# A change to a kernel

A Trainium2 kernel in raw Bass. Each change is traced through the code before it is run; then its result is given, and at the end why.

## The inputs

From the reference program:

~~~python
D_MODEL = 1024
BATCH = 1
SEQ = 512
DEPTH = 2
GRID_W = 64
D_GROUP = 256
N_GROUPS = 4
D_MIX = N_GROUPS * D_GROUP
HEAD_DIM = 64
CONV_A_WIDTH = 31
CONV_B_WIDTH = 3
SWA_Q_HEADS = D_GROUP // HEAD_DIM
SWA_KV_HEADS = 2
SWA_WINDOW = 128
SWA_BLOCK = 128
NA_HEADS = D_GROUP // HEAD_DIM
NA_KH_MAX = 8
NA_KW = 16
ROPE_THETA = 10000.0
EPS = 1e-6
NEG_INF = -1e30
SPLIT_SIZES = (
    D_GROUP, D_GROUP, D_GROUP,
    D_GROUP, D_GROUP, D_GROUP, D_GROUP,
    SWA_Q_HEADS * HEAD_DIM, SWA_KV_HEADS * HEAD_DIM,
    SWA_KV_HEADS * HEAD_DIM, D_GROUP,
    NA_HEADS * HEAD_DIM, NA_HEADS * HEAD_DIM,
    NA_HEADS * HEAD_DIM, D_GROUP,
)
D_IN = sum(SPLIT_SIZES)
POOL_GROUPS = 4
POOL_GROUP_DIM = D_MODEL // 16
POOL_WIDTH = POOL_GROUPS * POOL_GROUP_DIM
POOL_WINDOWS = (2, 4, 8, 16)
MLA_HEADS = 8
MLA_NOPE_DIM = D_MODEL // 16
MLA_ROPE_DIM = D_MODEL // 32
MLA_V_DIM = D_MODEL // 16
MLA_Q_RANK = 3 * D_MODEL // 8
MLA_KV_RANK = D_MODEL // 4
Q_BLOCK = 128
LRU_HEADS = 4
def setup_inputs(seed=0):
    out = dict(first_inputs(seed))
    for name, value in second_inputs(seed + 1).items():
        if name != "x":
            out[name + "_2"] = value
    return out
def setup_inputs(seed=0):
    import zlib
    import numpy as np
    out = dict(_drawn_inputs(seed))
    spreads = {}
    factors = {'conv_a_b': 4.096,
     'ln_a_g': 3.239,
     'ln_a_b': 8.0,
     'swa_sink': 8.0,
     'na_rpb': 8.0,
     'g_q_2': 8.0,
     'g_kv_2': 6.788,
     'b_lru_a_2': 48.336,
     'b_lru_x_2': 23.309,
     'b_gate_2': 8.0}
    for name, (base, spread) in spreads.items():
        noise = np.random.default_rng([zlib.crc32(name.encode()), seed]).standard_normal(out[name].shape)
        drawn = base * np.exp(spread * noise) if base else spread * noise
        out[name] = __import__('jax').numpy.asarray(drawn.astype(out[name].dtype))
    for name, factor in factors.items():
        out[name] = (out[name] * factor).astype(out[name].dtype)
    return out
~~~

## The kernel

This version passes the check below. Parts that the changes do not touch are left out, as marked.

~~~python
from contextlib import ExitStack
import numpy as np
import concourse.bass as bass
from concourse import mybir
F32 = mybir.dt.float32
F32R = mybir.dt.float32r
ALU = mybir.AluOpType
ACT = mybir.ActivationFunctionType
P = 128
S = 512
D = 1024
KT = D // P
# ... lines 13 to 41 left out
class Count:
    def __init__(self, sem, start, segments):
        self.sem, self.start, self.at_, off = sem, start, {}, 0
        for seg, reps, names in segments:
            for k, name in enumerate(names):
                assert (seg, name) not in self.at_, name
                self.at_[seg, name] = (off + k + 1, len(names))
            off += reps * len(names)
        self.total = off
        COUNTS.append(self)
    def at(self, l, name, seg="", i=0):
        k, step = self.at_[seg, name]
        return l * self.total + i * step + (self.start + k)
    def end(self):
        return self.start + DEPTH * self.total
class Own:
    def __init__(self, sem):
        self.sem, self.n, self.recent = sem, 0, []
# ... lines 60 to 70 left out
B1_UNITS = ["a0", "a1", "dq", "dk", "dv", "dz", "bc", "bx", "bb", "cq", "ck", "cz", "bz", "az", "o0", "o1", "o2", "o3"]
B1_CHUNKS = [n for u in B1_UNITS for n in (("av" + u[1], "au" + u[1]) if u in ("a0", "a1") else (u + "0", u + "1"))]
B1_COLS = {"dq": 2560, "dk": 2816, "dv": 3072, "dz": 3328, "bc": 1024, "bx": 1280,
           "cq": 1792, "ck": 2048, "cz": 2304, "bb": 768, "bz": 1536, "az": 512}
N_CONST = 3
LN_STEP = 7
STEPS = 8
FILL = {0: "dz0", 1: "dz1", 2: "bc0", 3: "bc1", 4: "bx0", 5: "bx1", 6: "bb0", 7: "bb1",
        8: "cz1", 9: "bz0", 10: "bz1", 12: "az0", 13: "az1", 14: "o00", 15: "o01"}
PARTS = {11: (("az0", 0, 5),), 12: (("az0", 5, 8), ("az1", 0, 2)), 13: (("az1", 2, 8),)}
LAST_Y = 5
# ... lines 82 to 88 stand in the diff
            out += [f"y{i - 1}"] * low + ["cq0", "cq1", "ck0", "ck1", "cv"]
        if i == 1:
            out.append("dv1")
# ... lines 92 to 98 stand in the diff
            out.append(f"y{i}")
    return out + [f"y{2 * STEPS - 1}"] * low
def filled(name):
    return [i for i, n in FILL.items() if n == name][0]
# ... lines 103 to 114 left out
def _build(nc, dram, ctx):
    def sem(name):
        return ctx.enter_context(nc.semaphore(name))
# ... lines 118 to 122 left out
    H = two("H", [P, KT, S])
    Y = two("Y", [P, KT, S])
    W_hi = sb("W_hi", [P, SLOTS, 2048], F32R)
    before = ExitStack()
# ... lines 127 to 129 left out
    PRE = sb("PRE", [P, 2, S])
# ... lines 131 to 142 left out
    banks = [ctx.enter_context(nc.psum_tensor(f"bank{i}", [P, S], F32)) for i in range(8)]
    G, SC, TB, OB, NB = banks[0:2], banks[2:4], banks[4:6], banks[6], banks[7]
# ... lines 145 to 162 left out
    b1 = Block()
    b1.done = Count(sem("proj_done1"), 1, [("", 1, B1_CHUNKS)])
# ... lines 165 to 171 stand in the diff
    b1.aux = Count(sem("act_aux1"), 0, [("", 1, ["av0", "av1", "dz0", "dz1", "bc0", "bc1", "cz0", "cz1", "bz0", "bz1",
                                                 "ln0", "ln1", "az0", "az1"])])
    steps = [str(i) for i in range(2 * STEPS)]
    b1.sc = Count(sem("scores1"), 0, [("", 1, steps)])
    b1.red = Count(sem("rowmax1"), 0, [("", 1, steps)])
    b1.ex = Count(sem("exp1"), 0, [("", 1, steps)])
    b1.pn = Count(sem("probs1"), 0, [("", 1, steps)])
    b1.tr = Count(sem("transposed1"), 0, [("", 1, steps)])
    b1.pv = Count(sem("attended1"), 1, [("", 1, steps)])
    norms1 = ["n", "mean", "var"]
    b1.acc = Count(sem("norm_acc1"), 0, [("", 1, norms1)])
    b1.ss = Count(sem("norm_sum1"), 0, [("", 1, norms1)])
    b1.ms = Count(sem("norm_mean1"), 0, [("", 1, ["n"])])
    b1.rt = Count(sem("norm_root1"), 0, [("", 1, ["n", "var"])])
    b1.dg = Count(sem("norm_diag1"), 0, [("", 1, ["n", "var"])])
    b1.bc = Count(sem("norm_spread1"), 0, [("", 1, ["n", "var"])])
    b1.vt = Count(sem("values_rows1"), 0, [("", 1, ["0", "1", "c"])])
    b1.vd = Count(sem("values_done1"), 0, [("", 1, ["0", "1", "c"])])
    b1.layer = Count(sem("layer1"), 1, [("", 1, ["end"])])
# ... lines 191 to 199 left out
    def last_pair(names):
        return [{"g12": "pl0", "g13": "pl1"}.get(name, name) for name in names]
# ... lines 202 to 213 left out
    b2.hi = Count(sem("split_hi2"), 0, sp)
    b2.lo = Count(sem("split_lo2"), 0, sp)
    qnames = [f"q{jj}{a}" for jj in range(2) for a in range(2)]
    b2.pre = Count(sem("pre2"), 0, [("", 1, ["l3", "l4", "kr"]),
# ... lines 218 to 223 left out
    b2.free = Count(sem("proj_free2"), 1, [("", 1, ["kv0", "kv1", "kr"] + pools[:2]), ("h0", 1, heads_free),
                                            ("h1", 1, last_pair(heads_free)),
                                            ("mid", 1, late + gates), ("m", 3, gates), ("out", 1, outs),
                                            ("f", 3, downs), ("f3", 1, downs)])
# ... lines 228 to 320 left out
    def slot_of(b, l, k):
        return unit(b, l, k) % SLOTS
# ... lines 323 to 411 left out
    def three(pe, out, pairs, skip=False, begun=False, more=False):
        n = len(pairs)
        for k, (lhs, rhs) in enumerate(pairs):
            for a, b in ((0, 0), (0, 1), (1, 0)):
                mm = pe.matmul(out, lhs[a], rhs[b], start=(not begun and k == 0 and a == 0 and b == 0),
                               stop=(not more and k == n - 1 and a == 1), skip_group_check=skip or begun or more)
        return mm
    def tiles(src):
        return lambda p, k: src[p][:, k, :]
    def chunk_pairs(s, c, src, kts=range(KT), at=0):
        return [([w_tile(p, s, at + k, c * P, P) for p in range(2)],
                 [src[p][:, kt, :] for p in range(2)]) for k, kt in enumerate(kts)]
    def by_tiles(pe, slot, src, ready, between={}, out=G):
# ... lines 425 to 436 left out
        count, at = ready or (b.acc, l)
# ... lines 438 to 466 left out
    def b1_bank(name):
        if name in ("o10", "o11"):
            return SC[int(name[2])]
        kind = TB if name in ("av1", "au1", "dv0", "dv1") else SC if name[:2] == "dq" else G
# ... lines 471 to 504 left out
    def _(pe):
# ... lines 506 to 510 left out
        def by_halves(out, b, l, k, pairs):
            n = unit(b, l, k) - EARLY
            pe.wait_ge(w_lo, low_at(n, True))
            three(pe, out[:, :], pairs[:4], more=True)
            pe.wait_ge(w_lo, low_at(n))
            return three(pe, out[:, :], pairs[4:], begun=True)
# ... lines 517 to 519 left out
        for l in range(DEPTH):
            RAW, NORMED = operands(l)
            def free_bank(n):
# ... lines 523 to 525 left out
                name = {"dk0": "av0", "dk1": "au0", "dv0": "av1", "dv1": "au1", "dz0": "dk0",
                        "dz1": "dk1", "o20": "o00", "o21": "o01"}.get(B1_CHUNKS[n], B1_CHUNKS[n - 2])
# ... lines 528 to 534 left out
            def chunk(name):
                n = B1_CHUNKS.index(name)
                k, c = divmod(n, 2)
                if c == 0:
                    begin_unit(1, l, k)
                free_bank(n)
                out = b1_bank(name)
# ... lines 542 to 549 stand in the diff
                else:
                    mm = three(pe, out[:, :], chunk_pairs(slot_of(1, l, k), c, RAW if name in ("av1", "au1") else NORMED))
                mm.then_inc(b1.done.sem, 1)
            def part(name, first, last):
# ... lines 554 to 559 left out
                pairs = chunk_pairs(slot_of(1, l, k), c, NORMED)[first:last]
                mm = three(pe, b1_bank(name)[:, :], pairs, begun=first > 0, more=last < KT)
                if last == KT:
                    mm.then_inc(b1.done.sem, 1)
            def scores(i):
# ... lines 565 to 570 left out
                for q in range(2):
# ... lines 572 to 574 left out
                    mm = three(pe, SC[q][:, lo:hi], [([AQ[p][r, tq, qb:qb + P] for p in range(2)],
# ... lines 576 to 602 left out
            def attend(i):
# ... lines 604 to 608 left out
                if i >= 1:
                    pe.wait_ge(b1.pre.sem, b1.pre.at(l, f"y{i - 1}"))
# ... lines 611 to 631 left out
            for mm in by_tiles(pe, slot_of(1, l, 0), RAW, first_tiles(0, "n"), dict(zip((2, 6), norms)) if l else {}):
                mm.then_inc(b1.done.sem, 1)
            if l:
                chunk("av1")
                chunk("au1")
            else:
                for mm in by_tiles(pe, slot_of(1, l, 1), RAW, first_tiles(1, ""), dict(zip((4, 6), norms)), out=TB):
                    mm.then_inc(b1.done.sem, 1)
            begin_unit(1, l, 2)
            for mm in by_tiles(pe, slot_of(1, l, 2), NORMED, first_tiles(2, "m"), out=SC):
# ... lines 642 to 644 left out
            chunk("dk0")
            chunk("dk1")
            chunk("dv0")
            scores(0)
            chunk("dv1")
            values(0)
            for i in range(2 * STEPS):
                if i == 1:
                    values(1)
                if i == STEPS:
                    for name in ("cq0", "cq1", "ck0", "ck1"):
                        chunk(name)
                    scores(i)
                    banded_values()
                    chunk("cz0")
                if i % STEPS < STEPS - 1:
                    scores(i + 1)
                transposes(i)
                for piece in PARTS.get(i, ()):
# ... lines 664 to 670 stand in the diff
                    for c in range(2):
# ... lines 672 to 685 stand in the diff
            three(pe, SC[0][:, :], third[LAST_Y:LAST_Y + 1], begun=True).then_inc(b1.done.sem, 1)
            for name in B1_CHUNKS[31:]:
                chunk(name)
        for l in range(DEPTH):
# ... lines 690 to 697 left out
            for mm in by_tiles(pe, slot_of(2, l, 0), H, latent_tile,
# ... lines 699 to 701 left out
            for n, name in enumerate(lats[2:] + pools[:2]):
# ... lines 703 to 705 left out
                elif name == "lr1":
# ... lines 707 to 709 left out
                pairs = chunk_pairs(slot_of(2, l, k), c, H)
                if c == 0:
                    by_halves(G[0], 2, l, k, pairs).then_inc(b2.done.sem, 1)
                else:
                    three(pe, G[1][:, :], pairs).then_inc(b2.done.sem, 1)
# ... lines 715 to 723 left out
            for j in range(2):
                pe.wait_ge(b2.lo.sem, b2.lo.at(l, "l2"))
                for jj in range(2):
                    uk = 4 + 3 * jj
                    ju = unit(2, l, uk) + 6 * j
                    slot = slot_of(2, l, uk)
# ... lines 730 to 732 left out
                    def q_chunk(a):
                        lhs = [([w_tile(p, slot, kt, a * P, P) for p in range(2)],
                                [lat(p, kt) for p in range(2)]) for kt in range(3)]
                        return three(pe, G[a][:, :], lhs)
# ... lines 737 to 739 left out
                    three(pe, SC[0][:, :], [([w_tile(p, slot, 3 + kt, 0, P) for p in range(2)],
# ... lines 741 to 745 left out
                    three(pe, NB[:, :], [([w_tile(p, slot, 3 + kt, P, P) for p in range(2)],
                                          [lat(p, 3 + kt) for p in range(2)]) for kt in range(2)]
                          ).then_inc(b2.done.sem, 1)
                    def scores(s):
# ... lines 750 to 754 left out
                        for q in range(2):
                            qb = (2 * half + q) * P
                            w = P * b2_reach(s)[q][1]
                            mm = three(pe, SC[q][:, 0:w], [([Q2[p][0:96, qb:qb + P] for p in range(2)],
# ... lines 759 to 767 left out
                    first = chunk_pairs(slot_of(2, l, uk + 1), 0, H)
                    three(pe, G[0][:, :], first[:5], more=True)
                    for s in range(4):
# ... lines 771 to 773 left out
                        if ahead:
                            bank(b2.free, f"q{jj}1")
                            second = chunk_pairs(slot_of(2, l, gk), 1, H)
                            three(pe, G[1][:, :], second[:ahead], more=True)
# ... lines 778 to 787 left out
                        if s == 0:
                            three(pe, G[0][:, :], first[5:], begun=True).then_inc(b2.done.sem, 1)
                        elif ahead:
                            three(pe, G[1][:, :], second[ahead:], begun=True).then_inc(b2.done.sem, 1)
                        else:
                            three(pe, G[s % 2][:, :], chunk_pairs(slot_of(2, l, gk), s % 2, H)).then_inc(b2.done.sem, 1)
# ... lines 794 to 797 left out
            def small(name, src, operand, out):
                pe.wait_ge(b2.lo.sem, b2.lo.at(l, *src))
                col = {"p": 0, "a": 2, "x": 4}[name[0]] + int(name[1])
                three(pe, out[:, :], [([w_tile(p, slot_of(2, l, 16), col, 0, P) for p in range(2)],
                                       [Y[p][:, operand, :] for p in range(2)])]).then_inc(b2.sm.sem, 1)
            def gate_chunks(k, bank_read, between=None):
                pairs = [chunk_pairs(slot_of(2, l, k), c, H) for c in range(2)]
                bank_read(0)
                by_halves(G[0], 2, l, k, pairs[0]).then_inc(b2.done.sem, 1)
                bank_read(1)
                if between:
                    three(pe, G[1][:, :], pairs[1][:4], more=True)
                    between()
                    three(pe, G[1][:, :], pairs[1][4:], begun=True).then_inc(b2.done.sem, 1)
                else:
                    three(pe, G[1][:, :], pairs[1]).then_inc(b2.done.sem, 1)
# ... lines 814 to 820 left out
            gate_chunks(17, lambda c: pe.wait_ge(b2.free.sem, b2.free.at(l, f"pl{c}", "h1")),
                        lambda: [small(f"p{c}", (f"pm{c}", "mid"), c, SC[c]) for c in range(2)])
            gate_chunks(18, lambda c: pe.wait_ge(b2.free.sem, b2.free.at(l, f"g1{2 + c}", "mid")))
            def branches(seg, i, k):
                slot, n = slot_of(2, l, k), unit(2, l, k) - EARLY
                for c in range(2):
                    pe.wait_ge(b2.brf.sem, b2.brf.at(l, str(c), seg, i) - 2)
                    pe.wait_ge(b2.aux.sem, b2.aux.at(l, "rx1", "mid"))
                    pool_, mla, lru = ((SC[0], TB[0], SC[1]), (TB[1], OB, NB))[c]
                    pe.wait_ge(w_lo, low_at(n, True))
                    three(pe, mla[:, :], chunk_pairs(slot, c, Y, (2, 3, 4, 5), 0))
                    pe.wait_ge(w_lo, low_at(n))
                    pe.wait_ge(b2.pre.sem, b2.pre.at(l, "py1", "mid"))
                    pe.wait_ge(b2.lo.sem, b2.lo.at(l, "py1", "mid"))
                    three(pe, lru[:, :], chunk_pairs(slot, c, Y, (6, 7), 4))
                    three(pe, pool_[:, :], chunk_pairs(slot, c, Y, (0, 1), 6)).then_inc(b2.br.sem, 1)
# ... lines 837 to 842 left out
            pe.wait_ge(b2.lo.sem, b2.lo.at(l, "b1", "m", 2))
# ... lines 844 to 846 left out
            pe.wait_ge(b2.lo.sem, b2.lo.at(l, "b1", "m3"))
            for c in range(2):
                three(pe, G[c][:, :], chunk_pairs(slot_of(2, l, 26), c, MRG)[6:], begun=True).then_inc(b2.done.sem, 1)
            for n in range(2, KT):
# ... lines 851 to 854 left out
                three(pe, G[c][:, :], chunk_pairs(slot_of(2, l, k), c, MRG)).then_inc(b2.done.sem, 1)
            def up(first, seg, i, bank_read):
                for n in range(KT):
# ... lines 858 to 863 left out
                    pairs = chunk_pairs(slot_of(2, l, first + n // 2), n % 2, H)
                    if seg == "f0" and n == 0:
                        three(pe, G[0][:, :], pairs[:KT - 1], more=True)
                        pe.wait_ge(b2.lo.sem, b2.lo.at(l, f"e{KT - 1}", "n2"))
                        three(pe, G[0][:, :], pairs[KT - 1:], begun=True).then_inc(b2.done.sem, 1)
                    else:
                        three(pe, G[n % 2][:, :], pairs).then_inc(b2.done.sem, 1)
                    if seg == "f0" and n == 0:
                        pe_sums(pe, b2, l, "e", (ACC2,))
            def down(first, seg, i, last_up):
                for n in range(KT):
# ... lines 875 to 880 left out
                    pairs = chunk_pairs(slot_of(2, l, first + n // 2), n % 2, Y)
                    if n == 0:
                        pe.wait_ge(b2.lo.sem, last_up(b2.lo, KT - 2))
                        three(pe, G[0][:, :], pairs[:KT - 1], more=True)
                        pe.wait_ge(b2.lo.sem, last_up(b2.lo, KT - 1))
                        three(pe, G[0][:, :], pairs[KT - 1:], begun=True).then_inc(b2.done.sem, 1)
                    else:
                        three(pe, G[n % 2][:, :], pairs).then_inc(b2.done.sem, 1)
# ... lines 889 to 899 left out
    def _(act):
# ... lines 901 to 918 left out
        def hi(b, l, name, out, in_, seg="", i=0, **more):
            act.wait_ge(*own.last(1))
            nc.scalar.activation(out, in_, ACT.Copy, **more).then_inc(b.hi.sem, own.event(b.hi, l, name, seg, i))
# ... lines 922 to 980 left out
        for l in range(DEPTH):
            RAW, NORMED = operands(l)
# ... lines 983 to 988 left out
            def chunk(name, begun=False, last=True):
                if not begun:
                    begin(name)
                n = B1_CHUNKS.index(name)
                kind, c, bank_ = name[:2], n % 2, b1_bank(name)
                if kind[0] == "o":
                    return
                act.wait_ge(b1.done.sem, b1.done.at(l, name))
                if kind in ("dq", "dk"):
                    hi(b1, l, name, from_columns((AQ if kind == "dq" else AK)[0][:, c, :]), in_rows(bank_[:, :]))
                elif kind == "dv":
                    act.wait_ge(*own.last(1))
                    nc.scalar.activation(from_columns(VT[:, c, 0:S]), in_rows(bank_[:, :]), ACT.Copy) \
                        .then_inc(act_step, own.step())
                    act.wait_ge(*own.last(1))
                    nc.scalar.activation(VT[:, c, S:S + HD].rearrange("p (c r) -> p r c", r=8),
                                         in_rows(bank_[:, :])[:, :, 0:8], ACT.Copy) \
                        .then_inc(act_step, own.step())
# ... lines 1007 to 1015 stand in the diff
                elif kind == "bc":
                    act.wait_ge(*own.last(1))
                    nc.scalar.activation(CB[:, c, :], bank_[:, :], ACT.Copy) \
                        .then_inc(b1.aux.sem, own.event(b1.aux, l, name))
                elif kind == "cq":
                    act.wait_ge(b1.pre.sem, b1.pre.at(l, name))
                    hi(b1, l, name, AQ[0][:, c, :], PRE[:, c, :])
                elif name == "ck0":
                    act.wait_ge(b1.pre.sem, b1.pre.at(l, name))
                    for g in range(2):
                        hi(b1, l, f"ck{g}", AK[0][:, g, :], PRE[:, 0, :], scale=MS[:, 640 + g:641 + g])
                elif name == "ck1":
                    act.wait_ge(b1.lo.sem, b1.lo.at(l, "cq1"))
                    act.wait_ge(*own.last(1))
                    nc.scalar.activation(PRE[:, 1, :], bank_[:, :], ACT.Copy) \
                        .then_inc(b1.vt.sem, own.event(b1.vt, l, "c"))
# ... lines 1032 to 1038 stand in the diff
            begin("av1")
            for k in range(KT):
                act.wait_ge(b1.pre.sem, b1.pre.at(l, f"m{k}"))
# ... lines 1042 to 1050 left out
            for name in ("dq0", "dq1", "dk0", "dk1"):
                chunk(name, begun=True)
            chunk("dv0")
# ... lines 1054 to 1066 left out
            chunk("dv1")
            values(0)
            for i in range(2 * STEPS):
                if i == STEPS:
                    for name in ("cq0", "cq1", "ck0", "ck1"):
                        chunk(name)
# ... lines 1073 to 1075 left out
                    chunk("cz0")
# ... lines 1077 to 1081 left out
                    hi(b1, l, f"pt{i}a", near(PT1[0], i), TB[i % 2][:, :])
                else:
                    hi(b1, l, f"pt{i}a", PT1[0][:, 0:2, :], TB[0][:, :].rearrange("p (a n) -> p a n", a=2))
# ... lines 1085 to 1093 stand in the diff
                        nc.scalar.activation(HA[:, c, PAD_A:PAD_A + S], CA[:, c, :], ACT.Tanh, scale=0.5) \
                            .then_inc(b1.aux.sem, own.event(b1.aux, l, f"ln{c}"))
                if i in FILL:
                    chunk(FILL[i])
                h, half = (i % STEPS) // 2, i % 2
                r = slice(HD * (h % 2), HD * (h % 2) + HD)
                act.wait_ge(b1.pre.sem, b1.pre.at(l, f"y{i}"))
                if i < STEPS:
                    hi(b1, l, f"y{i}", by_columns(RAW[0][r, 6 + h // 2, :])[:, 32 * half:32 * half + 32],
# ... lines 1103 to 1109 stand in the diff
                load_b1(l + 1)
            else:
# ... lines 1112 to 1127 left out
        for l in range(DEPTH):
# ... lines 1129 to 1132 left out
            def q_latent(k):
                act.wait_ge(b2.done.sem, b2.done.at(l, ("q00", "q01", "q2")[k]))
                col = P2["g_lat"] + k
                hi(b2, l, f"l{k}", lat(0, k), G[k % 2][:, :], scale=PAR2[:, col:col + 1])
# ... lines 1137 to 1139 left out
            for k in (3, 4):
                act.wait_ge(b2.pre.sem, b2.pre.at(l, f"l{k}"))
# ... lines 1142 to 1146 left out
            act.wait_ge(b2.pre.sem, b2.pre.at(l, "kr"))
# ... lines 1148 to 1158 left out
            for j in range(2):
                for jj in range(2):
# ... lines 1161 to 1164 left out
                    def q_part(a):
                        act.wait_ge(b2.pre.sem, b2.pre.at(l, f"q{jj}{a}", f"h{j}"))
# ... lines 1167 to 1169 left out
                    for a in range(2):
                        hi(b2, l, f"k{jj}{a}", K2[0][0:64, a, :], SC[0][a * 64:(a + 1) * 64, :], f"h{j}")
# ... lines 1172 to 1178 left out
                    for s in range(4):
# ... lines 1180 to 1188 left out
                        elif s < 3:
# ... lines 1190 to 1192 left out
                        if (j, jj, s) == (1, 1, 1):
                            for c in range(2):
                                act.wait_ge(b2.pre.sem, b2.pre.at(l, f"uc{c}", "h0"))
# ... lines 1196 to 1208 left out
            act.wait_ge(b2.pre.sem, b2.pre.at(l, "pm0", "mid"))
            hi(b2, l, "pm0", Y[0][:, 0, :], PRE[:, 0, :], "mid")
            prep(2, l, 18)
            for c in range(2):
# ... lines 1213 to 1233 left out
                if c == 0:
                    act.wait_ge(b2.pre.sem, b2.pre.at(l, "pm1", "mid"))
# ... lines 1236 to 1243 left out
            def third_tanh(turn, seg, i, first):
                for c in range(2):
                    act.wait_ge(b2.free.sem, b2.free.at(l, f"t{c}", seg, i))
                    act.wait_ge(*own.last(1))
                    nc.scalar.activation(PR[:, c, :], PR[:, c, :], ACT.Tanh, scale=0.5,
                                         bias=HB[:, bass.ds(turn + (first + c), 1)]) \
                        .then_inc(b2.aux.sem, own.event(b2.aux, l, f"t{c}", seg, i))
            for name, tile in (("lh0", 6), ("lh1", 7), ("py0", 0), ("py1", 1)):
                act.wait_ge(b2.pre.sem, b2.pre.at(l, name, "mid"))
# ... lines 1253 to 1256 left out
            def merged(seg, i, tile):
                for c in range(2):
                    act.wait_ge(b2.pre.sem, b2.pre.at(l, f"b{c}", seg, i))
                    hi(b2, l, f"b{c}", MRG[0][:, bass.ds(tile + c, 1), :].rearrange("p a n -> p (a n)"),
                       PRE[:, c, :], seg, i, scale=0.5)
# ... lines 1262 to 1277 left out
            def up(k, seg, i):
                for n in range(KT):
# ... lines 1280 to 1285 left out
                    act.wait_ge(b2.pre.sem, b2.pre.at(l, f"u{n}", seg, i))
# ... lines 1287 to 1300 left out
            for k in range(KT):
# ... lines 1302 to 1305 left out
                if l + 1 < DEPTH:
                    act.wait_ge(b2.pre.sem, b2.pre.at(l, f"x{k}", "f3"))
# ... lines 1308 to 1311 left out
    def _(dve):
        own = Own(dve_step)
        def lo(b, l, name, out, in_, hi_, seg="", i=0, half=False, behind=1):
# ... lines 1315 to 1421 left out
        def row_max(b, l, name, reach, masks, scale, exp_scale, seg="", i=0, sink=None, at=(PR, 0)):
# ... lines 1423 to 1425 left out
            for q in range(2):
                part = slice(*reach[q])
                to = slice(at[1] + reach[q][0], at[1] + reach[q][1])
                nc.vector.tensor_tensor_reduce(at[0][:, q, to], SC[q][:, part], masks[q], scale, -3e38, ALU.add,
# ... lines 1430 to 1475 left out
        for l in range(DEPTH):
# ... lines 1477 to 1481 left out
            RAW, NORMED = operands(l)
# ... lines 1483 to 1520 left out
            def rope(name, c):
                bank_ = G[c]
# ... lines 1523 to 1533 left out
                nc.vector.tensor_tensor(PRE[:, c, :], TMP[:, 0, :], TMP[:, 1, :], ALU.add) \
                    .then_inc(b1.pre.sem, own.event(b1.pre, l, name))
            def chunk(name):
# ... lines 1537 to 1543 left out
                elif kind in ("dz", "cz"):
# ... lines 1545 to 1550 left out
                elif kind == "bx":
# ... lines 1552 to 1554 left out
                        .then_inc(b1.free.sem, own.event(b1.free, l, name))
                elif kind == "bb":
                    dve.wait_ge(*own.last(1))
# ... lines 1558 to 1565 stand in the diff
                        .then_inc(b1.free.sem, own.event(b1.free, l, name))
                    src, scale = (CB, 0.5) if kind == "bz" else (CA, 0.25)
                    dve.wait_ge(*own.last(0))
                    nc.vector.scalar_tensor_tensor(pre, pre, scale, src[:, c, :], ALU.mult, ALU.mult) \
                        .then_inc(b1.pre.sem, own.event(b1.pre, l, "y" + name))
                elif kind == "cq":
# ... lines 1572 to 1574 left out
                elif name == "ck0":
                    rope(name, c)
                    for g in range(2):
                        dve.wait_ge(b1.hi.sem, b1.hi.at(l, f"ck{g}"))
                        dve.wait_ge(*own.last(1))
# ... lines 1580 to 1588 stand in the diff
                    src, w = CX[:, c, j:j + S], par("conv_b_w", c * 3 + j)
                    dve.wait_ge(*own.last(0))
                    if j == 0:
# ... lines 1592 to 1596 left out
            def lo_y(i):
# ... lines 1598 to 1600 left out
                if i < STEPS:
                    part = slice(32 * half, 32 * half + 32)
                    lo(b1, l, f"y{i}", by_columns(RAW[1][r, tile, :])[:, part],
                       PRE[r, i % 2, 0:256].rearrange("p (c r) -> p c r", r=8),
                       by_columns(RAW[0][r, tile, :])[:, part])
                else:
                    lo(b1, l, f"y{i}", RAW[1][r, tile, cols], PRE[r, i % 2, 0:256], RAW[0][r, tile, cols])
# ... lines 1608 to 1612 left out
            for k in range(KT + 1):
                if k < KT:
                    col = GAINS["b1"][l] + k
                    dve.wait_ge(*own.last(0))
                    nc.vector.scalar_tensor_tensor(PRE[:, k % 2, :], X[:, k, :], PARF[:, col:col + 1], NB[:, :],
                                                   ALU.mult, ALU.mult) \
                        .then_inc(b1.pre.sem, own.event(b1.pre, l, f"m{k}"))
# ... lines 1620 to 1635 left out
            chunk("dq0")
            chunk("dq1")
            conv_a(FIRST_TAPS[1])
            chunk("dk0")
            conv_a(FIRST_TAPS[2])
            chunk("dk1")
# ... lines 1642 to 1651 left out
            def norm_step(i, turn):
                if (i, turn) == (LN_STEP + 2, "exp"):
# ... lines 1654 to 1659 left out
                elif (i, turn) == (LN_STEP + 2, "probs"):
# ... lines 1661 to 1665 left out
                    nc.vector.tensor_tensor(square, CA[:, 1, :], CA[:, 1, :], ALU.mult) \
                        .then_inc(dve_step, own.step())
# ... lines 1668 to 1676 stand in the diff
                    nc.vector.tensor_tensor(CA[:, c, :], CA[:, c, :], NB[:, :], ALU.mult) \
                        .then_inc(dve_step, own.step())
# ... lines 1679 to 1685 stand in the diff
                    nc.vector.scalar_tensor_tensor(CA[:, c, :], HA[:, c, PAD_A:PAD_A + S], 1.0, CA[:, c, :],
                                                   ALU.add, ALU.mult).then_inc(dve_step, own.step())
            for i in range(2 * STEPS):
                if i == STEPS:
                    lo_y(i - 1)
                    for name in ("cq0", "cq1", "ck0"):
                        chunk(name)
# ... lines 1693 to 1696 left out
                    chunk("cz0")
# ... lines 1698 to 1707 left out
                n_taps = TAPS.get(i, (0, 0, 0))
# ... lines 1709 to 1711 left out
                norm_step(i, "exp")
# ... lines 1713 to 1715 left out
                if i in (5, 6):
                    conv_b(i - 5)
# ... lines 1718 to 1723 stand in the diff
                if i == 0:
                    chunk(FILL[0])
# ... lines 1726 to 1728 left out
                dve.wait_ge(b1.pv.sem, b1.pv.at(l, str(i)))
                dve.wait_ge(*own.last(0 if i == 0 or i in late_fill else 1))
# ... lines 1731 to 1737 stand in the diff
                if i != LN_STEP:
                    conv_a(n_taps[2])
# ... lines 1740 to 1742 left out
            for k in range(KT):
# ... lines 1744 to 1752 left out
                else:
# ... lines 1754 to 1758 left out
                    elif k < KT - 1:
# ... lines 1760 to 1779 left out
        for l in range(DEPTH):
# ... lines 1781 to 1805 left out
            for n in range(2):
                dve.wait_ge(b2.done.sem, b2.done.at(l, f"kv{n}"))
                dve.wait_ge(*own.last(1))
                nc.vector.tensor_copy(GT[:, n, :], G[n][:, :]).then_inc(b2.free.sem, own.event(b2.free, l, f"kv{n}"))
# ... lines 1810 to 1812 left out
            def q_latent(k):
                dve.wait_ge(b2.hi.sem, b2.hi.at(l, f"l{k}"))
                dve.wait_ge(*own.last(1))
                nc.vector.tensor_copy(GT[:, 2 + k, :], G[k % 2][:, :]).then_inc(dve_step, own.step())
# ... lines 1817 to 1830 left out
            for k in (3, 4):
                dve.wait_ge(*own.last(1))
                nc.vector.scalar_tensor_tensor(PRE[:, k % 2, :], GT[:, k - 3, :], par("g_lat", k),
                                               NB[:, :], ALU.mult, ALU.mult) \
                    .then_inc(b2.pre.sem, own.event(b2.pre, l, f"l{k}"))
# ... lines 1836 to 1842 left out
            nc.vector.tensor_tensor(TMP[64:96, 0, :], G[1][64:96, :], CS2[64:96, :], ALU.mult) \
                .then_inc(dve_step, own.step())
            dve.wait_ge(*own.last(1))
            nc.vector.tensor_tensor(TMP[64:96, 1, :], G[1][96:128, :], CS2[96:128, :], ALU.mult) \
# ... lines 1847 to 1851 left out
            nc.vector.tensor_tensor(PRE[64:96, 1, :], PRE[64:96, 1, :], RB2[64:96, :], ALU.mult) \
                .then_inc(b2.pre.sem, own.event(b2.pre, l, "kr"))
            def receive(name, out, seg):
                dve.wait_ge(b2.done.sem, b2.done.at(l, name, seg))
                dve.wait_ge(*own.last(1))
                nc.vector.tensor_tensor(out, G[int(name[-1]) % 2][:, :], RB2[:, :], ALU.mult) \
# ... lines 1858 to 1880 left out
            def pooled(c):
# ... lines 1882 to 1896 left out
                for g, (sum_, w) in enumerate(sums):
# ... lines 1898 to 1909 left out
                    if g:
                        ins.then_inc(b2.pre.sem, own.event(b2.pre, l, f"pm{c}", "mid"))
                    else:
                        ins.then_inc(dve_step, own.step())
            for j in range(2):
                for jj in range(2):
                    def q_scale(a):
# ... lines 1917 to 1922 left out
                        nc.vector.tensor_tensor(PRE[64:96, a, :], PRE[64:96, a, :], PRE[96:128, a, :], ALU.add) \
                            .then_inc(b2.pre.sem, own.event(b2.pre, l, name, f"h{j}"))
# ... lines 1925 to 1938 left out
                        def at(part):
                            return Y[part][r, bass.ds(2 * j + (2 + jj), 1), half * 256:(half + 1) * 256].rearrange(
                                "p a n -> p (a n)")
# ... lines 1942 to 1944 left out
                    def convolved(c, t):
# ... lines 1946 to 1950 left out
                        else:
                            ins = nc.vector.scalar_tensor_tensor(out[:, t:], u[:, 0:S - t], w, out[:, t:], ALU.mult,
                                                                 ALU.add)
                            if t == 3:
                                ins.then_inc(b2.pre.sem, own.event(b2.pre, l, f"uc{c}", "h0"))
# ... lines 1956 to 2009 left out
            for c in range(2):
# ... lines 2011 to 2015 left out
                nc.vector.tensor_tensor_scan(PRE[:, c, :], L[:, c, 4, :], L[:, c, 2, :], 0.0, ALU.mult, ALU.add) \
                    .then_inc(b2.pre.sem, own.event(b2.pre, l, f"lh{c}", "mid"))
# ... lines 2018 to 2020 left out
            for c in range(2):
                dve.wait_ge(b2.sm.sem, b2.sm.at(l, f"p{c}"))
                dve.wait_ge(*own.last(1))
                nc.vector.tensor_scalar(PRE[:, c, :], SC[c][:, :], par("scale", c), None, ALU.mult) \
                    .then_inc(b2.pre.sem, own.event(b2.pre, l, f"py{c}", "mid"))
# ... lines 2026 to 2030 left out
            def merged(seg, i, gates_at, tile):
                for c in range(2):
                    A_, B_, C_ = ((SC[0], TB[0], SC[1]), (TB[1], OB, NB))[c]
                    dve.wait_ge(b2.br.sem, b2.br.at(l, str(c), seg, i))
                    dve.wait_ge(b2.aux.sem, gates_at(c))
                    def gate(g):
                        return GT[:, bass.ds(tile + (8 * g + c), 1), :].rearrange("p a n -> p (a n)")
                    dve.wait_ge(*own.last(1))
                    nc.vector.scalar_tensor_tensor(TMP[:, 0, :], gate(0), 1.0, A_[:, :], ALU.add, ALU.mult) \
                        .then_inc(dve_step, own.step())
                    dve.wait_ge(*own.last(1))
                    nc.vector.scalar_tensor_tensor(TMP[:, 1, :], gate(1), 1.0, B_[:, :], ALU.add, ALU.mult) \
                        .then_inc(dve_step, own.step())
                    dve.wait_ge(*own.last(0))
                    nc.vector.tensor_tensor(TMP[:, 0, :], TMP[:, 0, :], TMP[:, 1, :], ALU.add) \
                        .then_inc(dve_step, own.step())
                    dve.wait_ge(*own.last(0))
                    nc.vector.scalar_tensor_tensor(TMP[:, 1, :], PR[:, c, :], 1.0, C_[:, :], ALU.add, ALU.mult) \
                        .then_inc(b2.brf.sem, own.event(b2.brf, l, str(c), seg, i))
                    dve.wait_ge(*own.last(0))
                    nc.vector.tensor_tensor(PRE[:, c, :], TMP[:, 0, :], TMP[:, 1, :], ALU.add) \
                        .then_inc(b2.pre.sem, own.event(b2.pre, l, f"b{c}", seg, i))
                    def at(part):
                        return MRG[part][:, bass.ds(tile + c, 1), :].rearrange("p a n -> p (a n)")
                    lo(b2, l, f"b{c}", at(1), PRE[:, c, :], at(0), seg, i, half=True)
# ... lines 2056 to 2081 left out
            def up(seg, i):
                for n in range(KT):
                    dve.wait_ge(b2.aux.sem, b2.aux.at(l, f"u{n}", seg, i))
                    dve.wait_ge(*own.last(1))
                    nc.vector.tensor_tensor(PRE[:, n % 2, :], TMP[:, n % 2, :], TMP[:, n % 2, :], ALU.mult) \
                        .then_inc(b2.pre.sem, own.event(b2.pre, l, f"u{n}", seg, i))
                    lo(b2, l, f"u{n}", Y[1][:, n, :], PRE[:, n % 2, :], Y[0][:, n, :], seg, i)
            def down(seg, i, after=False):
                for n in range(KT):
# ... lines 2091 to 2100 left out
                    ins.then_inc(b2.pre.sem, own.event(b2.pre, l, f"x{n}", seg))
# ... lines 2102 to 2250 left out
~~~

## The check

Each version is built for the chip and then run in the instruction-level simulator with its race detector on. The run must end, and the outputs must be finite and agree with the reference within bounds. A version can fail by a data race, a semaphore race, a deadlock, NaN or inf, wrong values, a read of memory that it has not written, or a refusal by the build. The simulator fills memory that was never written with NaN and refuses most reads of bytes that still belong to an earlier tile. The race detector takes semaphore waits and drains, with what follows from them, as order. Queue order serves between TensorE's matmuls and transposes, except in the row-tile case below; on another engine it does not order a compute instruction's write after an earlier compute instruction's read, whatever the distance. It also counts as data races, when nothing orders them, two engines on one PSUM bank and 32-partition quadrant, reads included; two matmuls from different row tiles of one tiling mode into one bank and quadrant; and two Pool instructions in which different Q7 cores both read or both write the same 16 partitions, the cores being counted from each operand's start partition. A wait on an engine's compute instruction covers its earlier compute instructions. Most reads of SBUF or PSUM bytes last written under another tensor's name are refused, padding included.

## Change 1, to the kernel above

~~~diff
--- before.py
+++ after.py
@@ -82,7 +82,7 @@
 FIRST_TAPS = (6, 4, 4, 5, 2, 6)
 IN_BANK = (26, CONV_A - 1)
 TAPS = {0: (1, 2, 1), 1: (1, 3, 2), 2: (1, 3, 2), 3: (1, 3, 1), 4: (1, 3, 2), 5: (1, 0, 1), 6: (1, 0, 1), 7: (1, 3, 0)}
-def b1_splits(low=False):
+def b1_splits(low=False, lag=2):
     out = [f"n{k}" for k in range(KT)] + [f"m{k}" for k in range(KT)] + ["dq0", "dq1", "dk0", "dk1", "dv0"]
     for i in range(2 * STEPS):
         if i == STEPS:
@@ -92,7 +92,7 @@
         out += [f"pt{i}a"] if i < STEPS else [f"pt{i}a", f"pt{i}b"]
         if low and i % STEPS:
             out.append(f"y{i - 1}")
-        fill = FILL.get(i - 1, "")
+        fill = FILL.get(i - lag, "")
         if fill[:2] in ("bz", "az"):
             out.append("y" + fill)
         if not low:
@@ -165,7 +165,7 @@
     split_names = b1_splits()
     b1.hi = Count(sem("split_hi1"), 0, [("", 1, split_names)])
     b1.lo = Count(sem("split_lo1"), 0, [("", 1, b1_splits(True))])
-    b1.pre = Count(sem("pre1"), 0, [("", 1, [n for n in split_names if n[0] in "my"
+    b1.pre = Count(sem("pre1"), 0, [("", 1, [n for n in b1_splits(lag=1) if n[0] in "my"
                                               or n in ("cq0", "cq1", "ck0")])])
     freed = [c for c in B1_CHUNKS if c[:2] not in ("dq", "dk", "dv", "bc") and c != "ck1"]
     b1.free = Count(sem("proj_free1"), 1, [("", 1, freed)])
@@ -542,8 +542,6 @@
                 if name in ("o00", "o01"):
                     pairs = chunk_pairs(slot_of(1, l, k), c, RAW)
                     three(pe, out[:, :], pairs[2:LAST_Y] + pairs[LAST_Y + 1:], more=True)
-                    if c:
-                        three(pe, out[:, :], pairs[:2], begun=True, more=True)
                     return
                 elif name[0] == "o":
                     mm = three(pe, out[:, :], chunk_pairs(slot_of(1, l, k), c, RAW))
@@ -664,7 +662,7 @@
                     part(*piece)
                 if i in FILL and i not in PARTS:
                     chunk(FILL[i])
-                if i == LN_STEP + 3:
+                if i == LN_STEP + 4:
                     pe_spread(pe, b1, l, "var")
                 if i == LN_STEP + 1:
                     pe.wait_ge(b1.acc.sem, b1.acc.at(l, "mean"))
@@ -672,14 +670,15 @@
                         mm = pe.matmul(NB[:, :], ones[:, :], CA[:, c, :], start=(c == 0), stop=(c == 1))
                     mm.then_inc(b1.ss.sem, 1)
                 attend(i)
-                if i == LN_STEP + 2:
+                if i == LN_STEP + 3:
                     pe_sums(pe, b1, l, "var", (ACC1,))
-                if i == 2 * STEPS - 2:
-                    pe.wait_ge(b1.lo.sem, b1.lo.at(l, "yaz1"))
-                    three(pe, G[0][:, :], chunk_pairs(slot_of(1, l, 14), 0, RAW, range(2)), begun=True, more=True)
             begin_unit(1, l, 15)
             third = chunk_pairs(slot_of(1, l, 15), 0, RAW)
-            three(pe, SC[0][:, :], third[:LAST_Y] + third[LAST_Y + 1:], more=True)
+            three(pe, SC[0][:, :], third[2:LAST_Y] + third[LAST_Y + 1:], more=True)
+            pe.wait_ge(b1.lo.sem, b1.lo.at(l, "yaz1"))
+            three(pe, SC[0][:, :], third[:2], begun=True, more=True)
+            for c in range(2):
+                three(pe, G[c][:, :], chunk_pairs(slot_of(1, l, 14), c, RAW, range(2)), begun=True, more=True)
             pe.wait_ge(b1.lo.sem, b1.lo.at(l, f"y{2 * STEPS - 1}"))
             for c in range(2):
                 three(pe, G[c][:, :], chunk_pairs(slot_of(1, l, 14), c, RAW, (LAST_Y,), LAST_Y), begun=True).then_inc(b1.done.sem, 1)
@@ -1007,9 +1006,9 @@
                     act.wait_ge(*own.last(0))
                     act.sem_inc(b1.vt.sem, own.event(b1.vt, l, str(c)))
                 elif kind in ("dz", "cz", "bz", "az"):
-                    if name in ("dz1", "cz0", "cz1", "bz0"):
-                        act.wait_ge(b1.free.sem, b1.free.at(l, {"dz1": "dz0", "cz0": "dz1", "cz1": "cz0",
-                                                                "bz0": "cz1"}[name]))
+                    if name != "dz0":
+                        act.wait_ge(b1.free.sem, b1.free.at(l, {"dz1": "dz0", "cz0": "dz1", "cz1": "cz0", "bz0": "cz1",
+                                                                "bz1": "bz0", "az0": "bz1", "az1": "az0"}[name]))
                     act.wait_ge(*own.last(1))
                     nc.scalar.activation(TH, bank_[:, :], ACT.Tanh, scale=0.5) \
                         .then_inc(b1.aux.sem, own.event(b1.aux, l, name))
@@ -1032,7 +1031,7 @@
             def merged(name):
                 c = int(name[2])
                 act.wait_ge(b1.pre.sem, b1.pre.at(l, "y" + name))
-                hi(b1, l, "y" + name, RAW[0][:, (2 if name[:2] == "bz" else 0) + c, :], PRE[:, (filled(name) + 1) % 2, :])
+                hi(b1, l, "y" + name, RAW[0][:, (2 if name[:2] == "bz" else 0) + c, :], PRE[:, filled(name) % 2, :])
             if l:
                 begin("av0")
             root(b1, l, "n")
@@ -1085,9 +1084,9 @@
                     hi(b1, l, f"pt{i}b", PT1[0][:, 2, :], TB[1][:, 0:256])
                 if i % STEPS < STEPS - 1:
                     softmax(i + 1)
-                if FILL.get(i - 1, "")[:2] in ("bz", "az"):
-                    merged(FILL[i - 1])
-                if i == LN_STEP + 4:
+                if FILL.get(i - 2, "")[:2] in ("bz", "az"):
+                    merged(FILL[i - 2])
+                if i == LN_STEP + 5:
                     for c in range(2):
                         act.wait_ge(ln_in, 2 * l + (c + 1))
                         act.wait_ge(*own.last(1))
@@ -1103,7 +1102,7 @@
                        PRE[r, i % 2, 0:256].rearrange("p (c r) -> p c r", r=8))
                 else:
                     hi(b1, l, f"y{i}", RAW[0][r, 4 + h // 2, half * 256:(half + 1) * 256], PRE[r, i % 2, 0:256])
-                if i == LN_STEP + 2:
+                if i == LN_STEP + 3:
                     root_of_sums(b1, l, "var", 2 * P)
             act.wait_ge(b1.layer.sem, b1.layer.at(l, "end"))
             if l + 1 < DEPTH:
@@ -1558,8 +1557,7 @@
                     nc.vector.tensor_tensor(CB[:, c, :], CB[:, c, :], bank_[:, :], ALU.mult) \
                         .then_inc(b1.free.sem, own.event(b1.free, l, name))
                 elif kind in ("bz", "az"):
-                    i = [k for k, n in FILL.items() if n == name][0]
-                    pre = PRE[:, (i + 1) % 2, :]
+                    pre = PRE[:, filled(name) % 2, :]
                     dve.wait_ge(b1.aux.sem, b1.aux.at(l, name))
                     dve.wait_ge(*own.last(0))
                     nc.vector.scalar_tensor_tensor(pre, TH, 1.0, bank_[:, :], ALU.add, ALU.mult) \
@@ -1580,9 +1578,9 @@
                         nc.vector.scalar_tensor_tensor(AK[1][:, g, :], PRE[:, 0, :], MS[:, 640 + g:641 + g],
                                                        AK[0][:, g, :].bitcast(F32), ALU.mult, ALU.subtract) \
                             .then_inc(b1.lo.sem, own.event(b1.lo, l, f"ck{g}"))
-            late_fill = {i + 1: n for i, n in FILL.items() if n[:2] in ("bz", "az")}
+            late_fill = {i + 2: n for i, n in FILL.items() if n[:2] in ("bz", "az")}
             def lo_fill(name):
-                tile, pre = (2 if name[:2] == "bz" else 0) + int(name[2]), PRE[:, (filled(name) + 1) % 2, :]
+                tile, pre = (2 if name[:2] == "bz" else 0) + int(name[2]), PRE[:, filled(name) % 2, :]
                 lo(b1, l, "y" + name, RAW[1][:, tile, :], pre, RAW[0][:, tile, :])
             def conv_b(c):
                 for j in range(3):
@@ -1668,9 +1666,9 @@
                     dve.wait_ge(*own.last(0))
                     nc.vector.tensor_tensor(ACC1[:, :], ACC1[:, :], square, ALU.add) \
                         .then_inc(b1.acc.sem, own.event(b1.acc, l, "var"))
-                elif (i, turn) == (LN_STEP + 3, "exp"):
+                elif (i, turn) == (LN_STEP + 4, "exp"):
                     diagonals(b1, l, "var", spread=False)
-                elif i == LN_STEP + 4:
+                elif i == LN_STEP + 5:
                     c = ("exp", "probs").index(turn)
                     dve.wait_ge(b1.bc.sem, b1.bc.at(l, "var"))
                     dve.wait_ge(*own.last(1))
@@ -1679,7 +1677,7 @@
                     dve.wait_ge(*own.last(0))
                     nc.vector.tensor_scalar(CA[:, c, :], CA[:, c, :], par("ln_g", c), par("ln_b", c),
                                             ALU.mult, ALU.add).then_inc(ln_in, own.reach(ln_in, 2 * l + (c + 1)))
-                elif i == LN_STEP + 5:
+                elif i == LN_STEP + 6:
                     c = ("exp", "probs").index(turn)
                     dve.wait_ge(b1.aux.sem, b1.aux.at(l, f"ln{c}"))
                     dve.wait_ge(*own.last(1))
@@ -1718,6 +1716,8 @@
                 if i in late_fill:
                     lo_fill(late_fill[i])
                 norm_step(i, "probs")
+                if FILL.get(i - 1, "")[:2] in ("bz", "az"):
+                    chunk(FILL[i - 1])
                 if i == LN_STEP:
                     conv_a(n_taps[2])
                     mark(b1.acc, l, "mean")
@@ -1731,7 +1731,7 @@
                 nc.vector.scalar_tensor_tensor(PRE[r, i % 2, 0:256], OB[of:of + HD, 0:256], 0.5, ZB[r, h // 2,
                                                half * 256:(half + 1) * 256], ALU.mult, ALU.mult) \
                     .then_inc(b1.pre.sem, own.event(b1.pre, l, f"y{i}"))
-                if i in FILL and i:
+                if i in FILL and i and FILL[i][:2] not in ("bz", "az"):
                     chunk(FILL[i])
                 if i in (0, 2, 3):
                     bias((i + 3) // 2)
~~~

### Trace

**Step 1. Hunks, in order.**
- `b1_splits` gains `lag`, default 2, which moves the names `ybz*`/`yaz*` in `b1.hi` and `b1.lo`.
- `b1.pre` is numbered with `lag=1`.
- PE: `o01` loses its early `pairs[:2]` on G[1].
- PE: `pe_spread` "var" goes from step 10 to 11, and `pe_sums` "var" from 9 to 10 (NB, ACC1).
- PE tail: tiles 0 and 1 for SC[0], G[0] and G[1] all follow one wait on `yaz1`.
- ACT: every gate except `dz0` waits for the previous gate's `b1.free` before it writes `TH`.
- ACT `merged`: PRE slot `filled % 2`, run at fill step + 2. Tanh of the norm moves from 11 to 12, and the root from 9 to 10.
- DVE: the gate `chunk` runs at fill step + 1, before `y{i}`, in PRE slot `filled % 2`. `late_fill` is now +2.
- DVE: norm steps move to 11, 12 and 13.

**Step 2. `b1.pre` numbering.** FILL has bz0 at 9, bz1 at 10, az0 at 12 and az1 at 13. DVE now runs `chunk(FILL[i - 1])` at i = 10, 11, 13, 14, ahead of `y{i}`. The emitted order is y9, ybz0, y10, ybz1, y11, y12, yaz0, y13, yaz1, y14, y15. `b1_splits(lag=1)` appends the fill of i-1 and then `y{i}` at each i, which gives the same list. `cq0`, `cq1` and `ck0` stay at i = 8.

**Step 3. `b1.hi` and `b1.lo` numbering.** ACT at step 11 issues pt11a, pt11b, `merged("bz0")`, y11; at 12 bz1, at 14 az0, at 15 az1. The list with lag 2 places `ybz0` after pt11b and before y11, so they match. For low splits the list is pt, y{i-1}, yfill. DVE's `late_fill` is {11: bz0, 12: bz1, 14: az0, 15: az1}. The line calling `lo_y(i-1)` is left out, but the count order puts it before `lo_fill`, which is printed ahead of the new chunk. The largest fill step + 2 is 15, so no name falls off the loop.

**Step 4. PRE slots.** Could the gate at step 10 overwrite y9, since both use PRE[:, 1]?
- `lo_y(9)` subtracts the hi part that ACT wrote from the same slot, so ACT's read precedes it.
- The gate's write follows `dve.wait_ge(*own.last(0))`, which covers that low split.
- Step 11: `lo_fill("bz0")` reads slot 1; `chunk("bz1")` writes slot 0 after y10's low split; y11 writes slot 1. The wait before y11 is `own.last(0)` because 11 is in `late_fill`.
- Step 13: az0 goes to slot 0 after `lo_y(12)`, and y13 to slot 1. 13 has left `late_fill`, so y13 waits `own.last(1)`. Slot 1 was last read by `lo_y(11)` in step 12, which is older than the skipped instruction.
- Step 10 is alike: y10 goes to slot 0, last read in step 9.
- Step 15: lo az1 from slot 1, then y15 into slot 1 under `last(0)`.

No two live values share a slot.

**Step 5. `TH`.** ACT writes `TH` for bz1 at step 10, while DVE reads bz0's `TH` in its own step 10. Unguarded, that would race. The extended map makes `bz1` wait for `bz0`'s free, and that increment sits on the `scalar_tensor_tensor` reading TH and the bank. az0 waits for bz1 and az1 for az0. All these names are in `freed`, in this order.

**Step 6. Do the new waits close a cycle?** ACT step 10 has issued pt10, softmax(11) and step 9's bz0 tanh before it waits for free bz0. DVE needs those, scores(11) from PE, and y9's hi. PE issues scores(11) and transposes(10) before `attend(10)`. Nothing DVE needs comes from after ACT's wait. ACT step 13 waits for free az0; DVE step 13 needs aux ln0/ln1 and az0, both from ACT step 12, and pt13. `merged("az0")` at 14 needs DVE step 13. No cycle appears.

**Step 7. Norm chain.**
- DVE `acc` var at (9, probs).
- PE `pe_sums` after `attend(10)`.
- ACT root after y10.
- DVE diagonals at (11, exp).
- PE spread at step 11, after scores(12) and before `attend(11)`.
- DVE (12, exp/probs) reads NB and signals `ln_in`.
- ACT step 12 does both tanh.
- DVE step 13 finishes CA.

Is there a cycle at step 12, where DVE's probs turn follows `lo_fill("bz1")`? That needs `merged("bz1")`, which ACT issues before its `ln_in` wait. DVE's step 11 exp turn needs the root, which hangs on y10 and `attend(10)`, both earlier.

NB: the sums matmul follows acc var, hence the mean reads. The spread follows dg, hence the root's read. ACC1 has no printed later write before the sums.

**Step 8. `aux` order and CA.** ACT emits bz1 (10), ln0 and ln1 (12, before `chunk(FILL[12])`), az0 (12), az1 (13), as listed in `b1.aux`. az0's DVE chunk reads CA[:, 0] at step 13, after both norm turns of that step; az1 follows at 14. The final CA is read.

**Step 9. Gate banks.** az0's first part on PE at step 11 writes G[0]. The `free_bank` default name is n-2, bz0, freed in DVE step 10. az1 at 12 needs bz1, freed at 11. o00 at 14 needs az0, freed at 13; o01 at 15 needs az1, freed at 14, ahead of y14. PE write, ACT read and DVE read in one bank are chained by done, aux and free.

**Step 10. Operands of o00.** It reads RAW tiles 2, 3, 4, 6, 7. Tile 3's low part now comes at DVE step 12. Is that ordered, with no wait naming it? `free_bank` waits for az0's free from step 13, after `lo_fill("bz1")` and `lo_y(11)` on DVE; a wait covers earlier instructions, and those low splits follow ACT's hi.

**Step 11. PE tail.** SC[0] starts with `third[2:5]` and `third[6:]`, then `third[:2]` after the wait for lo `yaz1`, then tile 5. G[0] and G[1] each hold five tiles from the loop, gain `range(2)` with weight index 0 and 1, then tile 5 after y15: eight apiece, none twice. `begun=True` keeps `start` off, so has_written bits are not cleared; per the Trainium skill's PSUM page such a matmul adds where the bit is set, and each bank was fully written by its group's first matmul. The removed wait on `yaz1` reappears before every tile 0/1 read. Unit 14's slot stays live until its `done` increments, still later.

**Step 12. Weighing.** The numbering, slots, `TH`, banks and sums all close. The riskiest access is the gate write into the slot of y{i-1}, closed by `own.last(0)` after the low split. The left-out bodies of `begin`, `attend` and `lo` carry the remaining doubt. The forecast is that this version passes.

Verdict before the run: it passes the check (chance of passing: 86 in 100).

### Result

The version passed the check. It also gave the right result on a Trainium2 chip.

## Why change 1 passed

A near version failed with a data race:

~~~text
RaceCondition: Single-core race (core 0)
WRITE(PRE) without proper synchronization with prior op READ(PRE) which is Activation instruction #139, but this WRITE is only synchronized with Activation instructions through #137.
Prior Instruction I-12252 : ACT Activation wait:S[exp1]>=12 out=[dt.float32r@H_hi_set+264192:[[4096, 64], [1, 256]]] in=[dt.float32@PRE_set+65536:[[1024, 64], [1, 256]], 0, 1, 0] func=ActivationFunctionType.Copy  update:S[split_hi1]++1
[cut]
~~~

From that version to this one:

~~~diff
--- before.py
+++ after.py
@@ -83,5 +83,5 @@
 IN_BANK = (26, CONV_A - 1)
 TAPS = {0: (1, 2, 1), 1: (1, 3, 2), 2: (1, 3, 2), 3: (1, 3, 1), 4: (1, 3, 2), 5: (1, 0, 1), 6: (1, 0, 1), 7: (1, 3, 0)}
-def b1_splits(low=False):
+def b1_splits(low=False, lag=2):
     out = [f"n{k}" for k in range(KT)] + [f"m{k}" for k in range(KT)] + ["dq0", "dq1", "dk0", "dk1", "dv0"]
     for i in range(2 * STEPS):
@@ -93,5 +93,5 @@
         if low and i % STEPS:
             out.append(f"y{i - 1}")
-        fill = FILL.get(i - 2, "")
+        fill = FILL.get(i - lag, "")
         if fill[:2] in ("bz", "az"):
             out.append("y" + fill)
@@ -166,5 +166,5 @@
     b1.hi = Count(sem("split_hi1"), 0, [("", 1, split_names)])
     b1.lo = Count(sem("split_lo1"), 0, [("", 1, b1_splits(True))])
-    b1.pre = Count(sem("pre1"), 0, [("", 1, [n for n in split_names if n[0] in "my"
+    b1.pre = Count(sem("pre1"), 0, [("", 1, [n for n in b1_splits(lag=1) if n[0] in "my"
                                               or n in ("cq0", "cq1", "ck0")])])
     freed = [c for c in B1_CHUNKS if c[:2] not in ("dq", "dk", "dv", "bc") and c != "ck1"]
~~~

The change makes `b1.pre` order differ from `b1.hi` order. DVE now runs `chunk(FILL[i - 1])` before `y{i}`, so it increments y9, ybz0, y10, ybz1, y11. ACT converts a gate one step later, so `b1.hi` needs lag 2. The line that keeps this right is `for n in b1_splits(lag=1)` in `b1.pre`.

The near version numbered `b1.pre` from `split_names`, with lag 2. There y10 had count 22: eight m, y0 to y7, cq0, cq1, ck0, y8, y9, then y10. DVE's real 22nd increment is ybz0, and y10 is the 23rd. ACT's wait for y10 could therefore pass after the bz0 gate.

The message's read fits y10. PRE+65536 is partition 64 with a row of 1024 elements, slot 0. H_hi_set+264192 is partition 64, tile 4, column 0. `exp1>=12` is softmax(11), issued in step 10. The unordered write is likely DVE's own y10 write, which followed the premature read; the message does not name it. The rule is the checker's, stated with the check: only waits and drains order a write after another engine's read. Lag 1 makes ACT wait for 23.

The trace in hindsight. The forecast was right. Step 2 decided it: it listed DVE's emission order and matched it to `b1_splits(lag=1)`, exactly what the near version lacked. Step 3 checked the separate lag 2 order.



Step 3 rested on the left-out call of `lo_y`, and step 9 on the partly printed `free_bank`. Step 12 kept doubt over `begin`, `attend` and `lo`. The simulator pass settles these for the checker, and the separate chip run gave the right result.

To carry over. When a change delays one consumer of a shared name list but not its producer by the same amount, write out each semaphore's increments in issue order and compare each with the list that numbers its waits.
